# A change to a kernel

A Trainium2 kernel in raw Bass. Each change is traced through the code before it is run; then its result is given, and at the end why.

## The inputs

From the reference program:

~~~python
D_MODEL = 1024
BATCH = 1
SEQ = 256
DEPTH = 1
GRID_W = 64
CTX_LEN = 256
N_MOD = 6
NORM_EPS = 1e-6
MIX_WIDTH = D_MODEL
RET_HEADS = 4
RET_WIDTH = MIX_WIDTH // 2
RET_DV = RET_WIDTH // RET_HEADS
RET_DK = RET_DV // 2
RET_CHUNK = 128
DIFF_HEADS = 4
DIFF_WIDTH = MIX_WIDTH - RET_WIDTH
DIFF_DV = DIFF_WIDTH // DIFF_HEADS
DIFF_D = DIFF_DV // 2
Q_BLOCK = 128
ROPE_DIM = RET_DK
ROPE_BASE = 10000.0
RET_QK_COLS = RET_HEADS * RET_DK
IN_SPLITS = (RET_QK_COLS, 2 * RET_QK_COLS, 2 * RET_QK_COLS + RET_WIDTH, 2 * RET_QK_COLS + 2 * RET_WIDTH, 2 * RET_QK_COLS + 2 * RET_WIDTH + DIFF_WIDTH, 2 * RET_QK_COLS + 2 * RET_WIDTH + 2 * DIFF_WIDTH)
IN_COLS = 2 * RET_QK_COLS + 2 * RET_WIDTH + 3 * DIFF_WIDTH
PEER_HEADS = 8
PEER_NKEYS = 128
PEER_N_EXPERTS = PEER_NKEYS * PEER_NKEYS
PEER_QDIM = 256
PEER_HALF = PEER_QDIM // 2
PEER_TOPK = 16
PEER_BLOCK = 128
D_PLE = 256
D_MIX = 2 * D_MODEL
GM_WIDTH = D_MIX // 2
GM_HEADS = 8
GM_HEAD_DIM = GM_WIDTH // GM_HEADS
def setup_inputs(seed=0):
    out = dict(first_inputs(seed))
    for name, value in second_inputs(seed + 1).items():
        if name != "x":
            out[name + "_2"] = value
    return out
def setup_inputs(seed=0):
    import zlib
    import numpy as np
    out = dict(_drawn_inputs(seed))
    spreads = {}
    factors = {'norm1_g': 8.0,
     'norm2_g': 8.0,
     'ret_norm_g': 8.0,
     'diff_qk_norm_g': 8.0,
     'diff_lambda': 5.666,
     'diff_norm_g': 31.422,
     'peer_w_query': 3.233,
     'peer_sub_keys': 3.243,
     'peer_u': 3.617,
     'peer_v': 3.233,
     'gm_ln_g_2': 91.11,
     'gm_ln_b_2': 200.0,
     'conv_b_2': 29.878,
     'ple_norm_2': 200.0,
     'ple_b_gate_2': 200.0,
     'ffn1_norm_2': 8.0,
     'mix_norm_2': 4.573,
     'gm_b_s_2': 28.2,
     'gm_out_norm_2': 8.0,
     'dt_bias_2': 3.046,
     'a_log_2': 4.511,
     'd_skip_2': 52.971,
     'ssm_norm_2': 8.0,
     'ffn2_norm_2': 8.0,
     'p_2': 2.884,
     'ple_w_gate_2': 4.152,
     'ple_w_proj_2': 2.893}
    for name, (base, spread) in spreads.items():
        noise = np.random.default_rng([zlib.crc32(name.encode()), seed]).standard_normal(out[name].shape)
        drawn = base * np.exp(spread * noise) if base else spread * noise
        out[name] = __import__('jax').numpy.asarray(drawn.astype(out[name].dtype))
    for name, factor in factors.items():
        out[name] = (out[name] * factor).astype(out[name].dtype)
    return out
~~~

## The kernel

This version passes the check below. Parts that the changes do not touch are left out, as marked.

~~~python
from contextlib import ExitStack
import numpy as np
import concourse.bass as bass
from concourse import mybir
F32 = mybir.dt.float32
F32R = mybir.dt.float32r
BF16 = mybir.dt.bfloat16
U32 = mybir.dt.uint32
ALU = mybir.AluOpType
ACT = mybir.ActivationFunctionType
AXX = mybir.AxisListType.X
MUL, ADD, SUB, MAX, MIN, EQ = ALU.mult, ALU.add, ALU.subtract, ALU.max, ALU.min, ALU.is_equal
EPS = 1e-6
# ... lines 14 to 22 left out
TB = 16
NBL = 256 // TB
# ... lines 25 to 30 left out
    at, out = 0, {}
# ... lines 32 to 41 left out
    def wait_ge(self, sem, value):
        if self.passed.get(sem.name, 0) < value:
            self.passed[sem.name] = value
            self.e.wait_ge(sem, value)
# ... lines 46 to 48 left out
    def did(self, ins, sem=None):
        sem = self.own if sem is None else sem
        self.given[sem.name] = self.given.get(sem.name, 0) + 1
        self.prev = (sem, self.given[sem.name])
        return ins.then_inc(sem, 1)
# ... lines 54 to 58 left out
U_FRONT, U_OUT1, U_QUERY, U_PEER = 0, 40, 48, 64
# ... lines 60 to 65 left out
PEER_U, PEER_V = {}, {}
# ... lines 67 to 76 left out
    gate = base if c == 0 else base + 4 + 6 * (c - 1)
# ... lines 78 to 84 left out
MOD_PE = list(range(8, 16))
NMOD = 16
def front_steps():
    steps = []
    def mods(*ns):
        steps.extend(("mod", n) for n in ns)
    def win(p, h, *more):
        steps.append(("win", p, h))
        steps.extend(more)
# ... lines 94 to 135 left out
    mods(32, 33)
    win(4, 2, ("score", 6), ("weigh", 4), ("turn", 5), ("rope", 5))
# ... lines 138 to 153 stand in the diff
assert len(HALVES) == U_OUT1
HALF_OF = {s: u for u, s in enumerate(HALVES)}
SPLIT = [u for u in range(U_END) if u >= U_OUT1 or HALVES[u][0] == "win"]
# ... lines 157 to 184 stand in the diff
    split = sum(1 for w in SPLIT if w < u)
# ... lines 186 to 194 left out
    evac, n = {}, 0
# ... lines 196 to 200 left out
WIN_EVAC = win_tables()
# ... lines 202 to 205 left out
    bank = win_bank(p, i)
# ... lines 207 to 209 left out
    return max(WIN_EVAC[p, i] for i in tiles_of(g))
TB_DIFF, TB_RET, TB_U, TB_Y = 16, 20, 24, 32
# ... lines 212 to 246 left out
N_PEER, N_F1, N_MIX, N_F2, N_PLE, N_END = range(6)
# ... lines 248 to 254 left out
def program(nc, wall, keys_d, cols_d, rows_d, bigrows_d, crow_d, wmod_d, dist_d, x_d, ctx_d, pT_d, gws_d, out_d, n_chunks):
    assert n_chunks * 2 == U_END
    with ExitStack() as es:
        def sb(name, *shape, dt=F32):
            return es.enter_context(nc.sbuf_tensor(name, [128, *shape], dt))
        def sem(name):
            return es.enter_context(nc.semaphore(name))
        PB = [es.enter_context(nc.psum_tensor(f"pb{i}", [128, 512], F32)) for i in range(8)]
# ... lines 263 to 266 left out
        HC = sb("HC", 2, 8, 256, dt=F32R)
        cols = sb("cols", NCOL)
# ... lines 269 to 274 stand in the diff
        fsc = sb("fsc", 3, 256)
        AW = 26000
        ar = sb("ar", AW)
        def col(name):
            return cols[:, COFF[name][0]:COFF[name][1]]
        def row(name):
            return rows[:, ROFF[name][0]:ROFF[name][1]]
        ident = col("ident")
# ... lines 283 to 303 left out
        s_hi, s_lov, s_lop, s_used, s_keys = (sem("s_hi"), sem("s_lov"), sem("s_lop"), sem("s_used"),
                                              sem("s_keys"))
        s_std = sem("s_std")
        s_tr, s_f, s_fh, s_fl = sem("s_tr"), sem("s_f"), sem("s_fh"), sem("s_fl")
        s_nd, s_nt, s_nf, s_nh, s_nl, s_eps = (sem("s_nd"), sem("s_nt"), sem("s_nf"), sem("s_nh"), sem("s_nl"),
                                               sem("s_eps"))
# ... lines 310 to 327 stand in the diff
        s_ob, s_oa, s_g, s_gc = sem("s_ob"), sem("s_oa"), sem("s_g"), sem("s_gc")
        s_gelu, s_w, s_wh, s_wl = sem("s_gelu"), sem("s_w"), sem("s_wh"), sem("s_wl")
# ... lines 330 to 351 left out
        LOW = {u: lows(u) for u in SPLIT}
        def used(u):
            return ORD[u] + 1
# ... lines 355 to 359 left out
        def summed(n):
            return s_modv, MOD_V.index(n) + 1
        def raw_half(u):
            return raw[:, (u // 2) % NRAW, (u % 2) * HF:(u % 2 + 1) * HF]
        def parts(u, pat=None, **kw):
            pair = (w_hi[:, ORD[u] % NH, :], w_lo[:, ORD[u] % NH, :])
            return pair if pat is None else [p.rearrange(pat, **kw) for p in pair]
        a1 = Arena()
        ctx = a1.get(2, 1024)
        crow = a1.get(1024)
        pjx = a1.get(2, 3072)
        pjc = a1.get(2, 1792)
        msk = a1.get(4, 1024)
        kTd = a1.get(4, 512)
        PT = a1.get(2, 1024)
        yv = a1.get(2, 1024)
        dist = a1.get(4, 512)
# ... lines 377 to 386 left out
        def pj(i, a, b):
            if i < 2:
                return pjx[:, i, a:b]
            o = CTX_AT[a // 512]
            return pjc[:, i - 2, a + o:b + o]
        lg = sm[:, 0:8]
# ... lines 393 to 397 left out
        dgn = fsc[:, 2, :].rearrange("p (i t) -> p i t", i=2)
# ... lines 399 to 405 stand in the diff
        s1, s2 = yv[:, 0, 0:512], yv[:, 1, 0:512]
# ... lines 407 to 410 left out
        mtmp = [pj(0, 1536, 2048), pj(1, 1536, 2048)]
        E = [[PT[:, r, p * 512:(p + 1) * 512] for p in range(2)] for r in range(2)]
        aa = [pj(0, 2048, 2560), pj(1, 2048, 2560)]
# ... lines 414 to 424 stand in the diff
        a5 = Arena(8192)
# ... lines 426 to 461 left out
        act1 = a3.get(3, 512)
# ... lines 463 to 470 stand in the diff
            if c < 19:
# ... lines 472 to 526 left out
        def ol(k, i):
            return [HC[:, s_, (k + 4) % 8, i * 128:(i + 1) * 128] for s_ in range(2)]
# ... lines 529 to 532 left out
        def y_block(i, k):
            return yv[:, i, k * 128:(k + 1) * 128]
# ... lines 535 to 555 left out
        def norm_half(s_, i, k):
# ... lines 557 to 563 stand in the diff
            if n < TB_DIFF:
                return PB[4 + n % 4 // 2][:, n % 2 * 256:n % 2 * 256 + 256]
            return PB[bank_of(n)[0]][:, 0:256]
        def sync_program(e):
            e.dma_start(cols[:, :], cols_d).then_inc(s_cols, 16)
            e.dma_start(crow_ctx, crow_d[1024:2048].partition_broadcast(128)).then_inc(s_crow, 16)
            e.dma_start(crow, crow_d[0:1024].partition_broadcast(128)).then_inc(s_crow, 16)
            for n in range(n_chunks):
# ... lines 572 to 575 left out
                if n == 6:
# ... lines 577 to 582 stand in the diff
                if n == U_QUERY // 2 + 4:
# ... lines 584 to 601 stand in the diff
                        e.wait_ge(*read(u))
                e.dma_start(raw[:, n % NRAW, :], wall[n]).then_inc(s_raw[n % NRAW], 16)
            for i in range(2):
                for hf in range(2):
                    s_ = slice(hf * 512, (hf + 1) * 512)
                    e.wait_ge(s_fin, 2 * i + hf + 1)
                    e.dma_start(out_d[i * 128:(i + 1) * 128, s_], gt[:, i, s_]).then_inc(s_out, 16)
            e.wait_ge(s_out, 64)
        def tensor_program(e):
            t = Engine(e, s_used)
            def mm(o, l, r, start, stop):
                return e.matmul(o, l, r, start=start, stop=stop, skip_group_check=True)
            def mm3(o, l, r, start, stop):
                mm(o, l[0], r[0], start, False)
                mm(o, l[0], r[1], False, False)
                return mm(o, l[1], r[0], False, stop)
            def block(n, src, nt=2):
                b, old = bank_of(n)
                if old is not None:
                    t.wait_ge(s_fl, old + 1)
                for i in range(nt):
                    ins = e.transpose(PB[b][:, i * 128:(i + 1) * 128], src(i), ident)
                t.did(ins, s_tr)
            def mod_block(n):
                u = HALF_OF["mod", n]
                w = raw_half(u).rearrange("p (k n) -> p k n", k=8)
                t.wait_ge(*landed(u))
                t.wait_ge(s_c2, 1)
                quarter, q = n % 8 // 2, MOD_PE.index(n)
                if quarter >= 2:
                    t.wait_ge(s_mod, quarter - 1)
                for k in range(8):
                    ins = mm(pm[quarter % 2][:, q, :], w[:, k, :], c2v[:, k, :], k == 0, k == 7)
                t.did(ins, s_modu)
# ... lines 636 to 663 left out
            def head_turn(bank, srcs):
# ... lines 665 to 670 stand in the diff
# ... lines 671 to 719 left out
                elif name == "weigh":
                    h = n % 4
                    t.wait_ge(s_atc, n + 1)
                    t.wait_ge(s_wev, group_done(5))
                    if n == 4:
                        t.wait_ge(s_ycp, 1)
                    for j in range(4):
                        ins = mm(PB[7][:, h * 128:(h + 1) * 128], aT[n % 2][:, j * 128:(j + 1) * 128],
                                 pj(j, 2560 + h * 128, 2560 + (h + 1) * 128), j == 0, j == 3)
                    t.did(ins, s_av)
# ... lines 730 to 764 stand in the diff
                    if after is not None:
                        after(n)
                t.did(ins, s_t0)
                for n in range(4):
                    if n == 3 and j != N_END:
                        turn_rows(j, 0)
                    t.did(tok_half(us[n], 1, banks, lambda i: lhs(n, i), False, n == 3), s_used)
# ... lines 772 to 781 left out
            def tok_major(u0, nk, banks, lhs, done, j, beside=None, middle=None):
# ... lines 783 to 793 left out
                if middle is not None:
# ... lines 795 to 824 stand in the diff
# ... lines 825 to 861 left out
            def g_block(n):
# ... lines 863 to 867 left out
                else:
                    t.wait_ge(s_gc, n - 1)
                for j in range(TB):
                    for k in range(3):
# ... lines 872 to 881 stand in the diff
                return [WR[:, c % 2, s_, a_:a_ + 128] for s_ in range(2)]
            for h in range(2 * NU):
# ... lines 884 to 887 left out
                for b in blocks_after(h):
# ... lines 889 to 902 stand in the diff
# ... lines 903 to 1047 left out
        def scalar_program(e):
            a = Engine(e, s_a)
            made = 0
            def act(out, in_, func, scale=1.0, bias=None, acc=None, sig=None, free=False):
                if not free:
                    a.settle()
                kw = {} if bias is None else {"bias": bias}
                if acc is not None:
                    kw["accum_out"] = acc
                a.did(e.activation(out, in_, func, scale=scale, **kw), sig)
            def ahead(u, only=False):
                nonlocal made
                while made < (ORD[u] + 1 if only else REACH[u]):
                    w = SPLIT[made]
                    a.wait_ge(*landed(w))
                    if made >= NH:
                        a.wait_ge(s_used, made - NH + 1)
                    act(w_hi[:, made % NH, :], raw_half(w), ACT.Copy, sig=s_hi)
                    made += 1
# ... lines 1067 to 1142 left out
            for name, n, *more in FRONT:
# ... lines 1144 to 1182 left out
                elif name == "score":
# ... lines 1184 to 1186 left out
                    for p in range(2):
                        m_ = mx[:, 2 * r + p:2 * r + p + 1]
                        a.wait_ge(s_mx, n + 1)
                        act(E[r][p], PB[4 + p][:, :], ACT.Exp, scale=qpos[:, i, 2 * h + p:2 * h + p + 1], bias=m_,
                            acc=sums[:, i, h, p:p + 1], sig=s_ex)
                elif name == "turn":
                    a.wait_ge(s_at, n + 1)
                    if n >= 2:
                        a.wait_ge(s_av, n - 1)
                    act(aT[n % 2], PB[6][:, :], ACT.Copy, sig=s_atc)
                elif name == "weigh" and n % 4 == 3:
                    i = n // 4
                    a.wait_ge(s_rr, i + 1)
                    a.wait_ge(s_av, n + 1)
# ... lines 1201 to 1231 stand in the diff
            norm(N_PEER, U_OUT1 + 7, scr3)
# ... lines 1233 to 1237 left out
            for c in range(8):
                for m in range(2):
                    ahead(U_QUERY + 2 * c + m)
                a.wait_ge(s_used, used(U_QUERY + 2 * c + 1))
                act(qT[:, 2 * c:2 * c + 2, :].rearrange("p a b -> p (a b)"), PB[4 + c % 2][:, :], ACT.Copy, sig=s_qa)
                if c:
                    scores_out(c - 1)
            ahead(PEER_U[0])
            scores_out(7)
            def gelu(c):
                a.wait_ge(s_used, used(PEER_U[c] + 1))
# ... lines 1249 to 1251 left out
            def g_copy(n):
                a.wait_ge(s_g, n + 1)
                if NBL <= n < 2 * NBL:
                    a.wait_ge(s_w, n - NBL + 1)
# ... lines 1256 to 1279 left out
            for c in range(64):
                if c < 63:
                    w_high(c + 1)
                if NU <= c + 2 < 64:
                    for m in range(2):
                        ahead(PEER_U[c + 2] + m)
                    a.wait_ge(s_w, c + 1)
# ... lines 1287 to 1289 left out
                if NBL + 2 + c < 4 * NBL:
# ... lines 1291 to 1296 stand in the diff
                    at = ffn_at(base, c)
                    for m in range(2):
                        ahead(at[0] + m)
                    a.wait_ge(s_used, used(at[0] + 1))
# ... lines 1301 to 1419 left out
        def vector_program(e):
            v = Engine(e, s_v)
            made = 0
            def tt(out, a_, b_, op, sig=None, free=False):
                if not free:
                    v.settle()
                v.did(e.tensor_tensor(out, a_, b_, op), sig)
            def ts(out, a_, c0, c1=None, op0=MUL, op1=None, sig=None):
                v.settle()
                if op1 is None:
                    v.did(e.tensor_scalar(out, a_, c0, None, op0), sig)
                else:
                    v.did(e.tensor_scalar(out, a_, c0, c1, op0, op1), sig)
            def stt(out, a_, s_, b_, op0=MUL, op1=ADD, sig=None, free=False):
                if not free:
                    v.settle()
                v.did(e.scalar_tensor_tensor(out, a_, s_, b_, op0, op1), sig)
            def cp(out, a_, sig=None):
                v.settle()
                v.did(e.tensor_copy(out, a_), sig)
# ... lines 1440 to 1445 left out
            def ahead(u):
                nonlocal made
                while made < REACH[u]:
                    w = SPLIT[made]
                    if w not in LO_POOL:
                        v.wait_ge(s_hi, made + 1)
                        tt(w_lo[:, made % NH, :], raw_half(w), w_hi[:, made % NH, :].bitcast(F32), SUB, sig=s_lov)
                    made += 1
# ... lines 1454 to 1512 left out
            def norm(j, last, add):
# ... lines 1514 to 1525 left out
                else:
                    norm_lows(j, 0, range(4))
                    v.wait_ge(s_used, used(last))
                    add(1)
                    norm_lows(j, 0, range(4, 8))
# ... lines 1531 to 1540 stand in the diff
                    v.wait_ge(*landed(u))
                    v.wait_ge(s_c2, 2)
# ... lines 1543 to 1551 stand in the diff
                for n in quarter:
# ... lines 1553 to 1601 left out
            def mean_squares(ysq, i, c0, at):
                y_ = yv[:, i, c0:c0 + 512]
                tt(ysq[:, i, :], y_, y_, MUL)
                red(r16[:, at:at + 4], heads4(ysq[:, i, :]))
            v.wait_ge(s_cols, 16)
            for name, n, *more in FRONT:
                if name == "mod" and n not in MOD_PE:
                    mod_block(n)
                elif name == "diag":
                    v.wait_ge(s_std, n + 1)
                    rcp(rs[:, 2 * n:2 * n + 2], rs[:, 2 * n:2 * n + 2])
                    for i in (2 * n, 2 * n + 1):
                        ts(dg4[:, i, :], ident, rs[:, i:i + 1], sig=s_nd)
# ... lines 1615 to 1621 stand in the diff
                    red(sa[:, 0:2], lamt.rearrange("p (a b) -> p a b", a=2), sig=s_lam)
                    v.wait_ge(s_lama, 1)
# ... lines 1624 to 1635 left out
                elif name == "unit":
                    v.wait_ge(s_wev, group_done(3 if n < 2 else 4))
                    unit(n, pj(n, 1536, 2048) if n < 2 else pj(n - 2, 2048, 2560))
                elif name == "rope":
# ... lines 1640 to 1643 left out
                    else:
                        v.wait_ge(s_wev, group_done(0))
# ... lines 1646 to 1651 stand in the diff
                    maxima(n)
                elif name == "turn" and n == 7:
                    combine(7)
# ... lines 1655 to 1676 stand in the diff
                        yh = heads4(yv[:, i, 512:1024])
# ... lines 1678 to 1688 stand in the diff
                    v.wait_ge(s_wev, group_done(2))
# ... lines 1690 to 1726 stand in the diff
                    c_ = slice(8 * half_, 8 * half_ + 8)
# ... lines 1728 to 1835 left out
            weighed_low(0)
# ... lines 1837 to 1843 stand in the diff
# ... lines 1844 to 1848 left out
                if c < 63:
# ... lines 1850 to 1861 stand in the diff
            norm(N_F1, PEER_V[63] + 1, lambda i: gated(i, gate5, actb[:, 0, :]))
            def ffn(base, n0):
                def gate_up(c):
                    at = ffn_at(base, c)
# ... lines 1866 to 1869 left out
                    v.wait_ge(s_used, used(at[1] + 1))
# ... lines 1871 to 2051 left out
        def gpsimd_program(e):
            p = Engine(e, s_p)
            made = 0
            def ahead(u):
                nonlocal made
                while made < REACH[u]:
                    w = SPLIT[made]
                    if w in LO_POOL:
                        if w in (U_PEER + 7, U_PEER + 20):
                            p.wait_ge(*LOW[w - 1])
                        p.wait_ge(s_hi, made + 1)
                        p.settle()
                        p.did(e.tensor_tensor(w_lo[:, made % NH, :], raw_half(w),
                                              w_hi[:, made % NH, :].bitcast(F32), SUB), s_lop)
# ... lines 2066 to 2076 stand in the diff
            p.did(e.memset(xbT[:, :, 0:4], 0.0), s_zero)
# ... lines 2078 to 2089 left out
        block = es.enter_context(nc.Block())
# ... lines 2091 to 2150 left out
    parts = {
        "c2": c2, "bmod": cols(a["b_mod"][0]), "n1": cols(a["norm1_g"][0]), "n2": cols(a["norm2_g"][0]),
        "mixg": np.concatenate([a["ret_norm_g"][0].T, a["diff_norm_g"][0].T], axis=1),
        "f1": cols(a["ffn1_norm_2"][0]), "mixn": cols(a["mix_norm_2"][0]),
        "catg": np.concatenate([cols(a["gm_out_norm_2"][0]), cols(a["ssm_norm_2"][0])], axis=1),
        "convw": a["conv_w_2"][0].reshape(4, 12, 128).transpose(2, 1, 0).reshape(128, 48),
# ... lines 2157 to 2168 left out
    dist = np.stack([np.maximum(d, 0), np.maximum(-d, 0), d + 256, 256 - d]).astype(f)
    dist = dist.reshape(4, 2, 128, 256).transpose(2, 0, 1, 3).reshape(128, 2048)
# ... lines 2171 to 2183 left out
~~~

## The check

Each version is built for the chip and then run in the instruction-level simulator with its race detector on. The run must end, and the outputs must be finite and agree with the reference within bounds. A version can fail by a data race, a semaphore race, a deadlock, NaN or inf, wrong values, a read of memory that it has not written, or a refusal by the build. The simulator fills memory that was never written with NaN and refuses most reads of bytes that still belong to an earlier tile.

## Change 1, to the kernel above

~~~diff
--- before.py
+++ after.py
@@ -138,16 +138,15 @@
     mods(34, 35)
     win(4, 3, ("evac", 4), ("score", 7), ("weigh", 5), ("turn", 6))
     mods(36, 37)
-    win(5, 0, ("weigh", 6), ("turn", 7), ("rturn", 0))
     mods(38, 39)
-    win(5, 1, ("weigh", 7), ("rturn", 1), ("mask", 0), ("mask", 1))
-    win(5, 2, ("rscore", 0), ("mask", 2), ("mask", 3))
-    win(5, 3, ("evac", 5), ("rscore", 1), ("rweigh", 0))
-    steps.extend([("dnorm", 0), ("rscore", 2), ("rweigh", 1), ("added", 1)])
-    mods(40, 41)
-    steps.extend([("rscore", 3), ("rweigh", 2)])
-    mods(42, 43)
-    steps.extend([("rweigh", 3), ("dblocks", 0), ("rnorm", 0)])
+    steps.extend([("weigh", 6), ("turn", 7), ("rturn", 0)])
+    win(5, 0, ("mask", 0), ("weigh", 7))
+    win(5, 1, ("rturn", 1), ("mask", 1), ("madd", 0))
+    win(5, 2, ("rscore", 0), ("mask", 2), ("dvar", 0), ("madd", 1))
+    win(5, 3, ("added", 1), ("rscore", 1), ("mask", 3), ("madd", 2), ("dnorm", 0), ("evac", 5))
+    steps.extend([("rweigh", 0), ("rscore", 2), ("madd", 3), ("rweigh", 1), ("dblocks", 0)])
+    steps.extend([("out", 0), ("rscore", 3), ("out", 1), ("rweigh", 2), ("rweigh", 3), ("rnorm", 0)])
+    steps.extend([("out", 2), ("out", 3)])
     return steps
 FRONT = front_steps()
 HALVES = [s for s in FRONT if s[0] == "win" or (s[0] == "mod" and s[1] < NMOD)]
@@ -157,28 +156,25 @@
 ORD = {u: n for n, u in enumerate(SPLIT)}
 LO_POOL |= {HALF_OF["win", p, h] for p in (0,) for h in range(4)}
 GATE2 = range(40, 48)
-MOD_V = [s[1] for s in FRONT if s[0] == "mod" and s[1] not in MOD_PE] + list(GATE2[4:])
+MOD_V = [s[1] for s in FRONT if s[0] == "mod" and s[1] not in MOD_PE] + list(GATE2)
 def mod_slot(n):
-    return (n % 4, (n - NMOD) // 4) if n < GATE2[0] else (4 + n % 2, (n - GATE2[0]) // 2)
+    return (n % 4, (n - NMOD) // 4) if n < GATE2[0] else (4, n - GATE2[0])
+def gate2_at(n):
+    return 26 + 2 * (n - GATE2[0])
 def mod_issue():
     at, u = {}, 0
     for s in FRONT:
         if s in HALF_OF:
             u = HALF_OF[s]
-        elif s[0] == "mod" or s[0] == "mask":
+        elif s[0] == "mod":
             at[s] = u
-    for n in GATE2[4:]:
-        at["mod", n] = U_OUT1 + 5
     out, chunk = {}, 0
-    for n in range(NMOD, 48):
-        if n < NMOD + 4:
-            before = HALF_OF["win", 0, 2]
-        elif n in GATE2[:2]:
-            before = at["mask", 3]
-        else:
-            before = at["mod", n - (2 if n in GATE2 else 4)]
+    for n in range(NMOD, GATE2[0]):
+        before = HALF_OF["win", 0, 2] if n < NMOD + 4 else at["mod", n - 4]
         chunk = max(chunk, (before + 9) // 2)
         out.setdefault(chunk, []).append(n)
+    for n in GATE2:
+        out.setdefault(PEER_V[gate2_at(n)] // 2, []).append(n)
     return out
 MOD_ISSUE = mod_issue()
 def reach(u):
@@ -269,6 +265,8 @@
         rows = sb("rows", NROW)
         x = sb("x", 2, 1024)
         x_keep = nc.dram_tensor("x_keep", (128, 2048), F32).ap()
+        crow_keep = nc.dram_tensor("crow_keep", (1024,), F32).ap()
+        gate_keep = nc.dram_tensor("gate_keep", (2 * 1024,), F32).ap()
         acs_keep = nc.dram_tensor("acs_keep", (16 * 256,), F32).ap()
         modT = sb("modT", 48, 2)
         sm = sb("sm", 64)
@@ -310,18 +308,20 @@
         s_t0 = sem("s_t0")
         s_xkeep, s_xback = sem("s_xkeep"), sem("s_xback")
         s_res = sem("s_res")
-        s_sp, s_spa, s_lg, s_lam, s_lama = sem("s_sp"), sem("s_spa"), sem("s_lg"), sem("s_lam"), sem("s_lama")
-        s_rawm = [sem(f"s_rawm{i}") for i in range(6)]
+        s_sp, s_spa, s_lam, s_lama = sem("s_sp"), sem("s_spa"), sem("s_lam"), sem("s_lama")
+        s_rawm = [sem(f"s_rawm{i}") for i in range(5)]
         s_crow, s_c2, s_modu, s_modv, s_mod = sem("s_crow"), sem("s_c2"), sem("s_modu"), sem("s_modv"), sem("s_mod")
-        s_mk, s_mka = sem("s_mk"), sem("s_mka")
+        s_mk, s_mka, s_mm = sem("s_mk"), sem("s_mka"), sem("s_mm")
         s_win, s_wev, s_sqk, s_qn, s_qs, s_qk, s_rk, s_ht, s_heads = (
             sem("s_win"), sem("s_wev"), sem("s_sqk"), sem("s_qn"), sem("s_qs"), sem("s_qk"), sem("s_rk"), sem("s_ht"),
             sem("s_heads"))
-        s_rsc, s_pt_, s_ry, s_yf = sem("s_rsc"), sem("s_ptm"), sem("s_ry"), sem("s_yf")
+        s_rsc, s_pt_, s_ry, s_rsq = sem("s_rsc"), sem("s_ptm"), sem("s_ry"), sem("s_rsq")
         s_sc, s_mx, s_ex, s_aa, s_at, s_atc, s_av = (sem("s_sc"), sem("s_mx"), sem("s_ex"), sem("s_aa"),
                                                      sem("s_at"), sem("s_atc"), sem("s_av"))
         s_rr, s_rv, s_rs, s_ret, s_ycp, s_dn = sem("s_rr"), sem("s_rv"), sem("s_rs"), sem("s_ret"), sem("s_ycp"), sem("s_dn")
-        s_ones, s_dg, s_row = sem("s_ones"), sem("s_dg"), sem("s_row")
+        s_dsq = sem("s_dsq")
+        s_gadd, s_gtn, s_gcp, s_gkeep, s_grow, s_ckeep, s_cback = (
+            sem("s_gadd"), sem("s_gtn"), sem("s_gcp"), sem("s_gkeep"), sem("s_grow"), sem("s_ckeep"), sem("s_cback"))
         s_qa, s_ks, s_kse = sem("s_qa"), sem("s_ks"), sem("s_kse")
         s_gs, s_ge, s_sel, s_selt, s_selc = (sem("s_gs"), sem("s_ge"), sem("s_sel"), sem("s_selt"),
                                                    sem("s_selc"))
@@ -399,7 +399,8 @@
         c2 = col("c2")
         c2v = c2.rearrange("p (k j) -> p k j", j=2)
         pm = [PB[6 + b][:, 0:16].rearrange("p (n j) -> p n j", j=2) for b in range(2)]
-        mod_raw = [msk[:, h, :] for h in range(4)] + [dist[:, 2 * h:2 * h + 2, :].rearrange("p a b -> p (a b)") for h in range(2)]
+        mod_raw = [msk[:, h, :] for h in range(4)] + [x[:, 0, :]]
+        crow2 = x[:, 1, :]
         G1 = sc[:, 0:16].rearrange("p (k j) -> p k j", j=2)
         G2 = sa[:, 0:8]
         qkg = row("qkg")
@@ -414,11 +415,10 @@
         aT = [pj(2, 2048, 2560), pj(3, 2048, 2560)]
         mx, cc, rr = sa[:, 0:4], sa[:, 4:6], sa[:, 8:16]
         r16 = sb_[:, 0:16]
-        ysq_d, ysq_r = kTd[:, 0:2, :], kTd[:, 2:4, :]
+        ysq_r = kTd[:, 2:4, :]
+        sq_junk = [mtmp[1], kTd[:, 0, :]]
         mg = col("mixg")
         gate = pjx[:, 0, 2048:3072]
-        ones1 = pj(2, 2560, 2688)
-        dg1 = pj(3, 2560, 2816).rearrange("p (a b) -> p a b", a=2)
         yo1 = pj(1, 0, 512)
         a3 = Arena()
         G = a3.get(2, 256, QI)
@@ -463,8 +463,8 @@
         act2 = x[:, :, :].rearrange("p i d -> p (i d)").rearrange("p (c n) -> p c n", c=4)
         act3 = fsc.rearrange("p a b -> p (a b)")[:, 0:512]
         act1f = act1.rearrange("p a b -> p (a b)")
-        gate5, ones2 = act1f[:, 0:1024], act1f[:, 1024:1152]
-        dg2 = act1f[:, 1152:1408].rearrange("p (a b) -> p a b", a=2)
+        gate5 = act1f[:, 0:1024]
+        gT = dgn[0:8, 0, :]
         def act_of(c):
             if c < 16:
                 return act0[:, c, :]
@@ -557,7 +557,7 @@
             return HX[:, s_, k, i * 128:(i + 1) * 128]
         def bank_of(n):
             for first, banks in ((TB_Y, (4, 5, 6, 7)), (TB_U, (6, 7)), (TB_RET, (4, 5)),
-                                 (TB_DIFF, (6, 7))):
+                                 (TB_DIFF, (0, 1, 2, 3))):
                 if n >= first:
                     return banks[(n - first) % len(banks)], n - len(banks) if n - first >= len(banks) else None
         def block_bank(n):
@@ -577,6 +577,9 @@
                     e.dma_start(rows[:, :], rows_d.partition_broadcast(128)).then_inc(s_rows, 16)
                 if n == 10:
                     e.dma_start(dist, dist_d.rearrange("p (a b) -> p a b", a=4)).then_inc(s_dist, 16)
+                if n == 11:
+                    e.wait_ge(s_c2, 3)
+                    e.dma_start(crow_keep.rearrange("(p d) -> p d", p=1), crow[0:1, :]).then_inc(s_ckeep, 16)
                 if n == U_QUERY // 2:
                     e.wait_ge(s_pt_, 8)
                     e.dma_start(skeep, keys_d).then_inc(s_keys, 16)
@@ -584,18 +587,19 @@
                     e.wait_ge(s_res, result(N_PEER, 1, 1))
                     e.dma_start(x_keep, x[:, :, :].rearrange("p i d -> p (i d)")).then_inc(s_xkeep, 16)
                 if n == PEER_V[44] // 2:
-                    e.wait_ge(s_w, 24)
+                    e.wait_ge(*summed(GATE2[7]))
                     e.dma_start(x[:, :, :].rearrange("p i d -> p (i d)"), x_keep).then_inc(s_xback, 16)
                 for m in MOD_ISSUE.get(n, []):
                     place, times = mod_slot(m)
                     if m < NMOD + 4:
                         e.wait_ge(*summed(7))
                         e.wait_ge(s_std, 2)
-                    elif m in GATE2[:2]:
-                        e.wait_ge(s_mk, 8)
-                        e.wait_ge(s_mka, 4)
+                    elif m == GATE2[0]:
+                        e.wait_ge(s_w, 24)
+                        e.wait_ge(s_ckeep, 16)
+                        e.dma_start(crow2, crow_keep.partition_broadcast(128)).then_inc(s_cback, 16)
                     else:
-                        e.wait_ge(*summed(m - (2 if m in GATE2 else 4)))
+                        e.wait_ge(*summed(m - (1 if m in GATE2 else 4)))
                     e.dma_start(mod_raw[place], wmod_d[m - NMOD]).then_inc(s_rawm[place], 16)
                 if n >= NRAW:
                     for u in (2 * (n - NRAW), 2 * (n - NRAW) + 1):
@@ -665,6 +669,16 @@
                 for j, s_ in enumerate(srcs):
                     ins = e.transpose(PB[bank][:, j * 128:(j + 1) * 128], s_, ident)
                 t.did(ins, s_ht)
+            def tok_half(u, i, banks, lhs, first, last):
+                t.wait_ge(*LOW[u])
+                for hf in range(2):
+                    ins = mm3(PB[banks[2 * i + hf]][:, :], lhs(i), [v_[:, hf * 512:(hf + 1) * 512] for v_ in parts(u)],
+                              first, last)
+                return ins
+            def gate_turned(first):
+                bank, half = (PB[3], 256) if first == NMOD else (PB[6], 0)
+                t.wait_ge(s_gadd, 1 if first == NMOD else 2)
+                t.did(e.transpose(bank[0:8, half:half + 128], modT[:, first:first + 8, 0], ident), s_gtn)
             for name, n, *more in FRONT:
                 if name == "mod" and n in MOD_PE:
                     mod_block(n)
@@ -730,35 +744,39 @@
                 elif name == "rscore":
                     base, m = 64 * (n % 2), n // 2
                     t.wait_ge(s_heads, 12)
-                    t.wait_ge(s_wev, WIN_EVAC[4, 2])
-                    t.wait_ge(s_atc, 8)
                     for jj in range(2):
                         if n:
                             t.wait_ge(s_pt_, 2 * n - 1 + jj)
                         for j in (2 * jj, 2 * jj + 1):
-                            ins = mm(PB[2 + 4 * jj][:, (j % 2) * 256:(j % 2) * 256 + 256],
+                            ins = mm(PB[4 + jj][:, (j % 2) * 256:(j % 2) * 256 + 256],
                                      kTr[base:base + 64, m, j * 128:(j + 1) * 128], qTr[base:base + 64, m, :], True, True)
                         t.did(ins, s_rsc)
                 elif name == "rweigh":
                     t.wait_ge(s_pt_, 2 * n + 2)
                     t.wait_ge(s_wev, group_done(1))
+                    t.wait_ge(s_atc, 8)
+                    t.wait_ge(s_ycp, 2)
                     for i in range(2):
                         for j in range(4):
-                            ins = mm(PB[4 + i][:, n * 128:(n + 1) * 128],
+                            ins = mm(PB[6 + i][:, n * 128:(n + 1) * 128],
                                      PT[:, n % 2, j * 256 + i * 128:j * 256 + i * 128 + 128],
                                      pj(j, 512 + n * 128, 512 + (n + 1) * 128), j == 0, j == 3)
                     t.did(ins, s_ry)
                 elif name == "dblocks":
+                    t.wait_ge(s_wev, WIN_EVAC[5, 1])
+                    gate_turned(NMOD)
                     t.wait_ge(s_dn, 2)
-                    t.wait_ge(s_pt_, 8)
                     for k in range(4):
+                        if k == 3:
+                            t.wait_ge(s_gcp, 1)
                         block(TB_DIFF + k, lambda i: y_block(i, 4 + k))
-            def tok_half(u, i, banks, lhs, first, last):
-                t.wait_ge(*LOW[u])
-                for hf in range(2):
-                    ins = mm3(PB[banks[2 * i + hf]][:, :], lhs(i), [v_[:, hf * 512:(hf + 1) * 512] for v_ in parts(u)],
-                              first, last)
-                return ins
+                elif name == "out":
+                    t.wait_ge(s_fl, TB_DIFF + n + 1)
+                    for i in range(2):
+                        if n == 0:
+                            t.wait_ge(s_fl, TB_DIFF + 2 + 2 * i)
+                        ins = tok_half(U_OUT1 + n, i, [0, 1, 2, 3], lambda i: ol(n, i), n == 0, False)
+                    t.did(ins, s_used)
             def last_four(us, banks, lhs, j, after=None):
                 for n in range(4):
                     ins = tok_half(us[n], 0, banks, lambda i: lhs(n, i), False, n == 3)
@@ -795,30 +813,13 @@
                     middle()
                 last_four([u0 + nk - 4 + n for n in range(4)], banks, lambda n, i: rows_(nk - 4 + n, i), j,
                           lambda n: after(nk - 4 + n))
-            def row_of(first, ones, dg, banks):
-                for k in range(8):
-                    yield
-                    t.wait_ge(s_dg, first + k + 1)
-                    t.did(mm(PB[banks[k // 4]][:, (k % 4) * 128:(k % 4 + 1) * 128], ones, dg[:, k % 2, :], True, True),
-                          s_row)
-            def row1():
-                t.wait_ge(s_ones, 1)
-                t.wait_ge(s_fl, TB_RET)
-                yield from row_of(0, ones1, dg1, [6, 7])
-            def retention_blocks():
-                t.wait_ge(s_yf, 2)
-                for k in range(4):
-                    t.wait_ge(s_ret, k + 1)
-                    block(TB_RET + k, lambda i: y_block(i, k))
-            t.wait_ge(s_wev, WIN_EVAC[5, 1])
-            t.wait_ge(s_pt_, 8)
-            steps1 = row1()
-            def row1_beside(k):
-                if k >= 1:
-                    next(steps1, None)
-                    next(steps1, None)
-            tok_major(U_OUT1, 8, [0, 1, 2, 3], ol, lambda k: (s_fl, TB_DIFF + k + 1), N_PEER, row1_beside,
-                      retention_blocks)
+            for k in range(4):
+                t.wait_ge(s_ret, k + 1)
+                block(TB_RET + k, lambda i: y_block(i, k))
+            def out1_rows(n, i):
+                t.wait_ge(s_fl, TB_RET + n + 1)
+                return ol(4 + n, i)
+            last_four([U_OUT1 + 4 + n for n in range(4)], [0, 1, 2, 3], out1_rows, N_PEER)
             def feat_half(u, out, j=None):
                 wv = parts(u, "p (k n) -> p k n", k=8)
                 t.wait_ge(*LOW[u])
@@ -872,10 +873,6 @@
                         ins = mm(PB[6 + r][:, j * QI:(j + 1) * QI], oneB[:, r, j // 2, :, j % 2],
                                  oneA[:, r, k, j // 2, :, j % 2], k == 0, k == 2)
                 t.did(ins, s_g)
-            def row2():
-                t.wait_ge(s_ones, 2)
-                t.wait_ge(s_gc, 4 * NBL)
-                yield from row_of(8, ones2, dg2, [6, 7])
             def weighed(c, m, i):
                 t.wait_ge(s_wl, c + 1)
                 a_ = m * 256 + i * 128
@@ -889,14 +886,13 @@
                     g_block(b)
             for b in (NBL, NBL + 1):
                 g_block(b)
-            steps = row2()
             for c in range(64):
                 if NU <= c + 2 < 64:
                     for m in range(2):
                         u_half(c + 2, m)
-                if c >= 51:
-                    next(steps, None)
-                    next(steps, None)
+                if c == 48:
+                    t.wait_ge(s_gc, 4 * NBL)
+                    gate_turned(GATE2[0])
                 if NBL + 2 + c < 4 * NBL:
                     g_block(NBL + 2 + c)
                 if c < 62:
@@ -1201,31 +1197,36 @@
                     for h in range(4):
                         act(yv[:, i, 512 + h * 128:640 + h * 128], PB[7][:, h * 128:(h + 1) * 128], ACT.Copy,
                             scale=rr[:, 4 * i + h:4 * i + h + 1], sig=s_ycp if h == 3 else None, free=h > 0)
+                    for h in range(4):
+                        act(sq_junk[i][:, h * 128:(h + 1) * 128], yv[:, i, 512 + h * 128:640 + h * 128], ACT.Square,
+                            acc=r16[:, 8 + 4 * i + h:9 + 4 * i + h], sig=s_dsq if h == 3 else None, free=h > 0)
                 elif name == "mask":
                     lf, lb = lg[:, n:n + 1], lg[:, 4 + n:5 + n]
                     a.wait_ge(s_dist, 16)
-                    a.wait_ge(s_mk, 2 * n + 1)
-                    act(msk[:, n, 0:512], mtmp[0], ACT.Exp)
-                    act(msk[:, n, 512:1024], dist[:, 2, :], ACT.Exp, scale=lf)
+                    a.wait_ge(s_mk, n + 1)
+                    act(msk[:, n, 0:512], mtmp[0], ACT.Exp, sig=s_mka)
+                    act(msk[:, n, 512:1024], dist[:, 2, :], ACT.Exp, scale=lf, free=True)
                     if n:
-                        a.wait_ge(s_mk, 2 * n)
-                    act(mtmp[1], dist[:, 3, :], ACT.Exp, scale=lb, sig=s_mka)
+                        a.wait_ge(s_mm, n)
+                    act(mtmp[1], dist[:, 3, :], ACT.Exp, scale=lb, sig=s_mka, free=True)
                 elif name == "dnorm":
                     a.wait_ge(s_rv, 1)
                     act(r16[:, 8:16], r16[:, 8:16], ACT.Sqrt, sig=s_rs)
                 elif name == "rweigh" and n == 3:
-                    for i in range(2):
-                        a.wait_ge(s_ry, 4)
-                        act(yv[:, i, 0:512], PB[4 + i][:, :], ACT.Copy, sig=s_yf)
+                    a.wait_ge(s_ry, 4)
+                    for h in range(4):
+                        act(sq_junk[1][:, h * 128:(h + 1) * 128], PB[6][:, h * 128:(h + 1) * 128], ACT.Square,
+                            acc=r16[:, h:h + 1], sig=s_rsq if h == 3 else None, free=h > 0)
                 elif name == "dblocks":
+                    a.wait_ge(s_gtn, 1)
+                    act(gT, PB[3][0:8, 256:384], ACT.Copy, sig=s_gcp)
                     for k in range(4):
                         high(TB_DIFF + k)
+                elif name == "out":
+                    ahead(U_OUT1 + n)
                 elif name == "rnorm":
-                    ahead(U_OUT1)
                     a.wait_ge(s_rv, 2)
                     act(r16[:, 0:8], r16[:, 0:8], ACT.Sqrt, sig=s_rs)
-            for k in range(1, 4):
-                ahead(U_OUT1 + k)
             for k in range(4):
                 high(TB_RET + k)
             ahead(U_OUT1 + 4)
@@ -1291,6 +1292,9 @@
                     g_copy(NBL + 2 + c)
                 if c < 62:
                     ahead(PEER_V[c] + 1)
+                if c == 48:
+                    a.wait_ge(s_gtn, 2)
+                    act(gT, PB[6][0:8, 0:128], ACT.Copy, sig=s_gcp)
             norm(N_F1, PEER_V[63] + 1, f_scr)
             def ffn(base, n0):
                 def gate_up(c):
@@ -1531,10 +1535,14 @@
                     inverse(j, 1)
                 norm_lows(j, 1, range(8))
             def mod_block(n):
+                c_ = crow
                 if n >= NMOD:
                     place, times = mod_slot(n)
                     w = mod_raw[place]
                     v.wait_ge(s_rawm[place], 16 * times + 16)
+                    if n >= GATE2[0]:
+                        v.wait_ge(s_cback, 16)
+                        c_ = crow2
                 else:
                     u = HALF_OF["mod", n]
                     w = raw_half(u)
@@ -1543,9 +1551,9 @@
                     v.did(e.scalar_tensor_tensor(junk, w, 1.0, crow_ctx, MUL, MUL, accum_out=modT[:, n, 1:2]))
                     v.wait_ge(s_c2, 3)
                 v.settle()
-                v.did(e.scalar_tensor_tensor(w, w, 1.0, crow, MUL, MUL, accum_out=modT[:, n, 0:1]), s_modv)
+                v.did(e.scalar_tensor_tensor(w, w, 1.0, c_, MUL, MUL, accum_out=modT[:, n, 0:1]), s_modv)
             def added_mods(a_, b):
-                tt(modT[:, a_:b, 0], modT[:, a_:b, 0], col("bmod")[:, a_:b], ADD)
+                tt(modT[:, a_:b, 0], modT[:, a_:b, 0], col("bmod")[:, a_:b], ADD, sig=s_gadd)
             def gains(h):
                 quarter = (2 * h, 2 * h + 1, 2 * h + 8, 2 * h + 9)
                 v.wait_ge(s_modu, max(MOD_PE.index(n) for n in quarter if n in MOD_PE) + 1)
@@ -1615,7 +1623,7 @@
                 elif name == "gammas":
                     v.wait_ge(s_rows, 16)
                     softplus(0, lg, row("logit"), sa[:, 0:8], sb_[:, 0:8], sc[:, 0:8], -1)
-                    ts(lg, lg, -1.0, sig=s_lg)
+                    ts(lg, lg, -1.0)
                     lp = row("lamp")
                     tt(lamt[:, 0:64], lp[:, 0:64], lp[:, 64:128], MUL)
                     tt(lamt[:, 64:128], lp[:, 128:192], lp[:, 192:256], MUL)
@@ -1646,6 +1654,8 @@
                         rope(pj(n - 4, 0, 512), n - 4, s_rk)
                 elif name == "added":
                     added_mods(NMOD, GATE2[0])
+                    ts(G2, modT[:, 32:40, 0], 1.0, op0=ADD)
+                    tt(G2, G2, col("n2"), MUL)
                 elif name == "score":
                     if n:
                         combine(n - 1)
@@ -1655,22 +1665,26 @@
                 elif name == "mask":
                     lf, lb = lg[:, n:n + 1], lg[:, 4 + n:5 + n]
                     v.wait_ge(s_dist, 16)
+                    if n:
+                        v.wait_ge(s_mka, 2 * n - 1)
+                    else:
+                        v.wait_ge(s_dsq, 1)
                     ts(mtmp[0], dist[:, 1, :], lb)
                     stt(mtmp[0], dist[:, 0, :], lf, mtmp[0], sig=s_mk)
-                    v.wait_ge(s_mka, n + 1)
-                    tt(msk[:, n, 512:1024], msk[:, n, 512:1024], mtmp[1], ADD, sig=s_mk)
+                elif name == "madd":
+                    v.wait_ge(s_mka, 2 * n + 2)
+                    tt(msk[:, n, 512:1024], msk[:, n, 512:1024], mtmp[1], ADD, sig=s_mm)
                 elif name == "rscore":
                     for jj in range(2):
                         v.wait_ge(s_rsc, 2 * n + jj + 1)
                         if n >= 2:
                             v.wait_ge(s_ry, n - 1)
-                        stt(PT[:, n % 2, jj * 512:(jj + 1) * 512], PB[2 + 4 * jj][:, :], 0.125,
+                        stt(PT[:, n % 2, jj * 512:(jj + 1) * 512], PB[4 + jj][:, :], 0.125,
                             msk[:, n, jj * 512:(jj + 1) * 512], MUL, MUL, sig=s_pt_)
+                elif name == "dvar":
+                    v.wait_ge(s_dsq, 2)
+                    ts(r16[:, 8:16], r16[:, 8:16], 1.0 / 128, EPS, MUL, ADD, sig=s_rv)
                 elif name == "dnorm":
-                    for i in range(2):
-                        v.wait_ge(s_ycp, i + 1)
-                        mean_squares(ysq_d, i, 512, 8 + 4 * i)
-                    ts(r16[:, 8:16], r16[:, 8:16], 1.0 / 128, EPS, MUL, ADD, sig=s_rv)
                     v.wait_ge(s_rs, 1)
                     rcp(r16[:, 8:16], r16[:, 8:16])
                     for i in range(2):
@@ -1678,11 +1692,14 @@
                         tt(yh, yh, bc(r16[:, 8 + 4 * i:12 + 4 * i], 2, 128), MUL, sig=s_dn)
                 elif name == "dblocks":
                     turn(TB_DIFF, 4)
+                elif name == "out":
+                    ahead(U_OUT1 + n)
+                elif name == "rweigh" and n == 3:
+                    v.wait_ge(s_ry, 4)
+                    cp(yv[:, 1, 0:512], PB[7][:, :])
+                    mean_squares(ysq_r, 1, 0, 4)
                 elif name == "rnorm":
-                    ahead(U_OUT1)
-                    for i in range(2):
-                        v.wait_ge(s_yf, i + 1)
-                        mean_squares(ysq_r, i, 0, 4 * i)
+                    v.wait_ge(s_rsq, 1)
                     ts(r16[:, 0:8], r16[:, 0:8], 1.0 / 128, EPS, MUL, ADD, sig=s_rv)
                     v.wait_ge(s_rs, 2)
                     rcp(r16[:, 0:8], r16[:, 0:8])
@@ -1690,37 +1707,16 @@
                     for h in range(4):
                         for i in range(2):
                             yh = yv[:, i, h * 128:(h + 1) * 128]
-                            stt(yh, yh, r16[:, 4 * i + h:4 * i + h + 1], pj(i, 1024 + h * 128, 1152 + h * 128), MUL, MUL,
+                            stt(yh, yh if i else PB[6][:, h * 128:(h + 1) * 128], r16[:, 4 * i + h:4 * i + h + 1], pj(i, 1024 + h * 128, 1152 + h * 128), MUL, MUL,
                                 sig=s_ret if i else None, free=h + i > 0)
-            def row_of(first, colap, dst, dg, banks):
-                for k in range(8):
-                    if k >= 2 or first:
-                        v.wait_ge(s_row, first + max(k - 1, 0))
-                    ts(dg[:, k % 2, :], ident, colap(k), sig=s_dg)
-                    yield
-                v.wait_ge(s_row, first + 8)
-                for b in range(2):
-                    cp(dst[:, b * 512:(b + 1) * 512], PB[banks[b]][:, :])
             def gated(i, gate_, yo):
+                v.wait_ge(s_grow, 16 if gate_ is gate else 32)
                 for hf in range(2):
                     xx = x[:, i, hf * 512:(hf + 1) * 512]
                     tt(yo, PB[2 * i + hf][:, :], gate_[:, hf * 512:(hf + 1) * 512], MUL)
                     tt(xx, xx, yo, ADD, sig=s_res)
-            ts(G2, modT[:, 32:40, 0], 1.0, op0=ADD)
-            tt(G2, G2, col("n2"), MUL)
-            v.wait_ge(s_av, 8)
-            steps = row_of(0, lambda k: modT[:, 16 + k, 0:1], gate, dg1, [6, 7])
-            for k in range(1, 4):
-                ahead(U_OUT1 + k)
-                for _ in range(2):
-                    next(steps, None)
             turn(TB_RET, 4)
             ahead(U_OUT1 + 4)
-            for _ in steps:
-                pass
-            for n in GATE2[4:]:
-                mod_block(n)
-            added_mods(GATE2[0], 48)
             norm(N_PEER, U_OUT1 + 7, lambda i: gated(i, gate, yo1))
             def top16(jobs):
                 for half_ in range(2):
@@ -1837,7 +1833,7 @@
             weigh(1)
             for n in range(NBL + 2, NBL + 4):
                 one_hots(n)
-            steps = row_of(8, lambda k: modT[:, 40 + k, 0:1], gate5, dg2, [6, 7])
+            mods_at = {gate2_at(n): n for n in GATE2}
             for c in range(64):
                 if c < 63:
                     weighed_low(c + 1)
@@ -1850,12 +1846,10 @@
                     ahead(PEER_V[c])
                 if NBL + 4 + c < 4 * NBL:
                     one_hots(NBL + 4 + c)
-                if 50 <= c < 54:
-                    next(steps, None)
-                    next(steps, None)
-                elif c == 56:
-                    for _ in steps:
-                        pass
+                if c in mods_at:
+                    mod_block(mods_at[c])
+                if c == 46:
+                    added_mods(GATE2[0], 48)
                 if c < 62:
                     ahead(PEER_V[c] + 1)
             v.wait_ge(s_xback, 16)
@@ -2066,11 +2060,17 @@
                     made += 1
             p.did(e.memset(epsc, EPS), s_eps)
             ahead(HALF_OF["win", 5, 3])
+            def gate_row(n, place):
+                keep = gate_keep[n * 1024:(n + 1) * 1024]
+                p.wait_ge(s_gcp, n + 1)
+                e.dma_start(keep.rearrange("(k t) -> k t", k=8), gT).then_inc(s_gkeep, 16)
+                p.wait_ge(s_gkeep, 16 * n + 16)
+                e.dma_start(place, keep.partition_broadcast(128)).then_inc(s_grow, 16)
             p.wait_ge(s_av, 8)
-            p.did(e.memset(ones1, 1.0), s_ones)
+            gate_row(0, gate)
             ahead(PEER_U[15] + 1)
             p.wait_ge(s_w, 24)
-            p.did(e.memset(ones2, 1.0), s_ones)
+            gate_row(1, gate5)
             p.wait_ge(s_res, result(N_MIX, 1, 1))
             e.dma_start(big[:, 0:2048], bigrows_d[0:2048].partition_broadcast(128)).then_inc(s_big, 16)
             e.dma_start(gw, gws_d.rearrange("p (h t) -> p h t", h=8)).then_inc(s_gw, 16)
~~~

### Trace

1. Hunks in order.
 - FRONT tail reordered: `madd`, `dvar` and `out` are new; the 40..43 mods leave.
 - `MOD_V`, `mod_slot`, `gate2_at`, `mod_issue`: all eight gate-2 mods move to c = 26, 28, ... 40, slot 4.
 - New DRAM `crow_keep`, `gate_keep`; semaphores changed; `s_rawm` has 5 entries.
 - `mod_raw[4] = x[:, 0, :]`, `crow2 = x[:, 1, :]`; `sq_junk`, `gT` are new views.
 - `bank_of`: TB_DIFF blocks move to banks 0..3.
 - Sync: crow saved at chunk 11; crow2 and x reloaded later.
 - Tensor: rscore in PB 4/5, rweigh in PB 6/7, `gate_turned`, `out`, `last_four` alone.
 - Scalar: Square sums, mask signals, gT copies.
 - Vector: mask/madd split, dvar, rnorm from PB[6], `mods_at`.
 - GpSimd: `gate_row` replaces the ones memsets.

2. Do the mask counts balance? Scalar mask n raises `s_mka` to 2n+1 after reading mtmp[0], and to 2n+2 after writing mtmp[1]. Vector mask n waits for 2n-1; for n=1 that is 1, the read in mask 0. madd n waits for 2n+2: 2, 4, 6, 8. Scalar mask n waits for `s_mm` n before rewriting mtmp[1]; for n=3 the count comes from madd 2, which Vector issues after mask 3. That mask needs only `s_mka` 5. No cycle exists. The middle activation carries no `s_mka`, but the ScalarE queue is strict FIFO by the Trainium skill's PSUM page, and the kernel's `s_ycp` group of four uses its last signal alike.

3. Is every msk half ready for rscore? madd 0 precedes rscore 0, madd 1 precedes rscore 1, madd 2 precedes rscore 2, and madd 3 precedes rscore 3. Each madd wait covers both scalar-written halves.

4. Can rscore 0 hit live data in PB 4/5? Those banks held score 7 and after it the `rturn` transposes, whose copies out rscore's `s_heads` 12 covers. Exp 7 precedes combine(7), which feeds turn 7, ahead on Tensor. rweigh 0 waits `s_atc` 8 for PB[6] and `s_ycp` 2 for PB[7]. Later rscore waits `s_pt_` 2n-1 and 2n. Those exclusions hold.

5. rscore 2 on Vector waits `s_ry` 1; Tensor issues rweigh 0 before rscore 2. rscore 3 waits `s_ry` 2 from rweigh 1, also earlier. The Vector dnorm wait `s_rs` 1 needs Scalar past mask 3, whose `s_mm` 3 comes from madd 2, ahead of dnorm. This chain advances.

6. Square sums: junk 1 is kTd[:, 0], free after `s_av` 8. At rweigh 3 Scalar reads PB[6] while Vector reads PB[7], different banks. rnorm waits `s_rsq` 1 before PB[6] is read by Vector, and each instruction has at most one PSUM tensor input, the other being pj.

7. DIFF blocks use PB 0, 1, 2, 3. Gate 1 is transposed to PB[3] columns 256..383; before k=3 Tensor waits `s_gcp` 1, so Scalar's read is over. out 0 waits `s_fl` 18 for PB 0/1 and `s_fl` 20 for PB 2/3. TB_RET blocks go to 4, 5, 4, 5; `s_pt_` 8 was waited in rweigh 3. These bank handovers hold.

8. Output accumulation: out 0 starts all four banks, out 1..3 continue, `last_four` adds the other four. Each of the eight units gives one `s_used`. `out1_rows` waits `s_fl` 21..24. Counts match.

9. Gate rows: gT is [8,128], written after `s_gtn`; GpSimd waits `s_gcp`, stores, waits `s_gkeep` 16 (then 32), broadcasts. `gated` waits `s_grow` 16 or 32. gate lies on pj(0, 2048:3072), free at `s_av` 8; gate5 lies on act1, free at `s_w` 24. The second transpose waits `s_gc` 64, and `s_gadd` 2 follows at c=46. The DRAM round trip is ordered.

10. Gate-2 loads: mod 40 waits `s_w` 24 and `s_ckeep` 16, and each later mod waits for its predecessor's sum. mod 41 is issued before chunk V[28], four chunks after V[26] if each trip holds one U and one V chunk. That is the same distance `(before + 9) // 2` gives. The omitted REACH values cannot be checked further. mod 47 finishes at c=40, and the x reload waits for it. x is protected.

11. The new crow save: `e.wait_ge(s_c2, 3)` then `e.dma_start(crow_keep..., crow[0:1, :]).then_inc(s_ckeep, 16)` at chunk 11. RAW on crow is closed. Who orders the end of this read before crow's bytes are reused? crow is a1 words 2048..3071 of `ar`, after ctx's 2048. `G = a3.get(2, 256, QI)` begins a fresh `Arena()`; 512·QI words reach past 2048 once QI exceeds 4. With j up to 15 at `j * QI:(j + 1) * QI` in a 512-column bank and 4·NBL blocks, QI appears to be 32, hence 16384 words. So G covers crow, if `Arena()` starts at word 0 (its definition is left out).

12. G's writers include the scalar `g_copy` calls, starting before trip c=0. They wait `s_g` and `s_w`. `s_ckeep` is a name new in this diff, with one increment and exactly one wait: Sync, at `m == GATE2[0]`, near chunk V[26]. That is after `s_w` 24, hence after many G writes. Could later weight DMAs on the same queue close it? Their `landed` counts cover other semaphores, and the Trainium skill's DMA page states that completion is not FIFO per issuing engine; only the full count of the DMA's own semaphore shows it is done. Neither Scalar nor Vector gets such an edge.

13. The crow read and the overlay writes are therefore formally unordered, though far apart in time. A detector based on semaphore edges reports this; one that orders a queue's DMAs would not. The chains of steps 2 to 10 show no hang or wrong value. The forecast is a data race on the old crow bytes, with some room for a pass because the arena start and the detector's view of one queue are not printed.

Verdict before the run: it fails with a data race (chance of passing: 50 in 100).

### Result

The version passed the check. It also gave the right result on a Trainium2 chip.

## Why change 1 passed

A near version was refused by the build:

~~~text
AssertionError: ran out of SBUF while allocating tensor ar (dt.float32[128, 26000]); need 104000B, have 96960B (base=132384, top=229344)
  line 2178, in kernel: program(nc, *aps, out, wall.shape[0])
  line 275, in program: ar = sb("ar", AW)
  line 255, in sb: return es.enter_context(nc.sbuf_tensor(name, [128, *shape], dt))
~~~

From that version to this one (the hunks that bear on the fault; 3 others are left out):

~~~diff
--- before.py
+++ after.py
@@ -161,5 +161,5 @@
     return (n % 4, (n - NMOD) // 4) if n < GATE2[0] else (4, n - GATE2[0])
 def gate2_at(n):
-    return 8 + 3 * (n - GATE2[0])
+    return 26 + 2 * (n - GATE2[0])
 def mod_issue():
     at, u = {}, 0
@@ -266,4 +266,5 @@
         x = sb("x", 2, 1024)
         x_keep = nc.dram_tensor("x_keep", (128, 2048), F32).ap()
+        crow_keep = nc.dram_tensor("crow_keep", (1024,), F32).ap()
         gate_keep = nc.dram_tensor("gate_keep", (2 * 1024,), F32).ap()
         acs_keep = nc.dram_tensor("acs_keep", (16 * 256,), F32).ap()
@@ -271,5 +272,4 @@
         sm = sb("sm", 64)
         fsc = sb("fsc", 3, 256)
-        late = sb("late", 2, 1024)
         AW = 26000
         ar = sb("ar", AW)
@@ -400,6 +400,6 @@
         c2v = c2.rearrange("p (k j) -> p k j", j=2)
         pm = [PB[6 + b][:, 0:16].rearrange("p (n j) -> p n j", j=2) for b in range(2)]
-        mod_raw = [msk[:, h, :] for h in range(4)] + [late[:, 0, :]]
-        crow2 = late[:, 1, :]
+        mod_raw = [msk[:, h, :] for h in range(4)] + [x[:, 0, :]]
+        crow2 = x[:, 1, :]
         G1 = sc[:, 0:16].rearrange("p (k j) -> p k j", j=2)
         G2 = sa[:, 0:8]
@@ -578,4 +578,7 @@
                 if n == 10:
                     e.dma_start(dist, dist_d.rearrange("p (a b) -> p a b", a=4)).then_inc(s_dist, 16)
+                if n == 11:
+                    e.wait_ge(s_c2, 3)
+                    e.dma_start(crow_keep.rearrange("(p d) -> p d", p=1), crow[0:1, :]).then_inc(s_ckeep, 16)
                 if n == U_QUERY // 2:
                     e.wait_ge(s_pt_, 8)
@@ -585,5 +588,5 @@
                     e.dma_start(x_keep, x[:, :, :].rearrange("p i d -> p (i d)")).then_inc(s_xkeep, 16)
                 if n == PEER_V[44] // 2:
-                    e.wait_ge(s_w, 24)
+                    e.wait_ge(*summed(GATE2[7]))
                     e.dma_start(x[:, :, :].rearrange("p i d -> p (i d)"), x_keep).then_inc(s_xback, 16)
                 for m in MOD_ISSUE.get(n, []):
@@ -593,5 +596,7 @@
                         e.wait_ge(s_std, 2)
                     elif m == GATE2[0]:
-                        e.wait_ge(s_used, used(U_OUT1 + 7))
+                        e.wait_ge(s_w, 24)
+                        e.wait_ge(s_ckeep, 16)
+                        e.dma_start(crow2, crow_keep.partition_broadcast(128)).then_inc(s_cback, 16)
                     else:
                         e.wait_ge(*summed(m - (1 if m in GATE2 else 4)))
@@ -1237,6 +1242,4 @@
                 a.wait_ge(s_used, used(U_QUERY + 2 * c + 1))
                 act(qT[:, 2 * c:2 * c + 2, :].rearrange("p a b -> p (a b)"), PB[4 + c % 2][:, :], ACT.Copy, sig=s_qa)
-                if c == 1:
-                    act(crow2, crow, ACT.Copy, sig=s_crow2)
                 if c:
                     scores_out(c - 1)
@@ -1539,5 +1542,5 @@
                     v.wait_ge(s_rawm[place], 16 * times + 16)
                     if n >= GATE2[0]:
-                        v.wait_ge(s_crow2, 1)
+                        v.wait_ge(s_cback, 16)
                         c_ = crow2
                 else:
~~~

The riskiest choice is where the gate-2 modulation slot and `crow2` live. The near version gave them their own tensor, `late = sb("late", 2, 1024)`, 8192 B per partition. Its message says `ar` needs 104000 B and has 96960 B, so it was 7040 B short. Without `late`, with the other tensors unchanged, 105152 B remain and 1152 B are spare. That capacity rule comes from the message.

Both views now borrow `x`: `mod_raw[4]` is `x[:, 0, :]` and `crow2` is `x[:, 1, :]`. `act2` also lies in `x`, so the first load waits `e.wait_ge(s_w, 24)`, and `gate2_at` starts at 26 instead of 8. The residual is restored only after `e.wait_ge(*summed(GATE2[7]))`, the sum Vector makes at c=40, so the reload cannot overwrite a slot or `crow2` still in use.

The arena copy of `crow` is saved to `crow_keep` after `s_c2` 3. Its reload waits `s_ckeep` 16, and Vector waits `s_cback` 16.

The near run shows only the space limit; dropping one of these waits was not run.

The trace in hindsight. Step 12 went wrong: "Neither Scalar nor Vector gets such an edge." It took the DMA page's "not FIFO per issuing engine" as covering every later DMA. The page's case is a later k = 1 DMA that says nothing about other engines. It also says that each engine's increment lands only after every earlier write from that engine. The later `wall` chunks go from the same Sync queue into `raw`, whose 128 partitions give k = 16 if the source `wall[n]`, whose shape is not printed, has 128 rows as well. Their full count therefore covers every engine the `crow_keep` save used, and within one queue of one engine a later packet's write comes after an earlier packet's read. Scalar's printed `a.wait_ge(*landed(w))` on later chunks, before the `g_copy` calls, carries that order. Step 13's "formally unordered" and its forecast of a race rest on the same error. That the detector credits the same chain is likely; its rule is not printed.

Step 10 protected the reload of `x`, but did not ask what `s_w` 24 does for the `act2` tiles there. No step weighed that the change adds no SBUF tensor and borrows `x` instead.

To carry over. When a change saves a buffer by DMA and later overlays it, check whether a waited, later DMA of the same queue uses every engine that the save used before calling the read unordered. When it borrows a live tensor to save space, check the wait before the first overwrite and the wait before the restore.
